# A change to a kernel

A Trainium2 kernel in raw Bass. Each change is traced through the code before it is run; then its result is given, and at the end why.

## The inputs

From the reference program:

~~~python
D_MODEL = 1024
BATCH = 1
SEQ = 256
DEPTH = 2
GRID_W = 64
N_HEADS = 8
KV_HEADS = 2
HEAD_DIM = 64
Q_PER_KV = N_HEADS // KV_HEADS
AXIS_DIM = HEAD_DIM // 2
ROPE_THETA = 10000.0
Q_BLOCK = 128
Q_DIM = N_HEADS * HEAD_DIM
KV_DIM = KV_HEADS * HEAD_DIM
CONV_CH = D_MODEL // 2
CONV_WIDTH = 31
IN_PROJ_DIM = Q_DIM + 2 * KV_DIM + 2 * CONV_CH
MIX_DIM = Q_DIM + CONV_CH
POOL_WINDOWS = (2, 4, 8, 16)
POOL_GROUPS = len(POOL_WINDOWS)
POOL_GC = D_MODEL // POOL_GROUPS
FFN_DIM = 2816
N_EXPERTS = 8
TOP_K = 2
EXPERT_DIM = 3584
PLE_DIM = 256
EPS = 1e-6
kernel_name = "hybrid_attn_conv_pool_moe_encoder"
_drawn_inputs = setup_inputs
def setup_inputs(seed: int = 0) -> dict:
    key = jax.random.key(seed)
    ks = iter(jax.random.split(key, 40))
    n_even = (DEPTH + 1) // 2
    n_odd = DEPTH // 2
    f32 = jnp.float32
    def nrm(shape, scale):
        return jax.random.normal(next(ks), shape, f32) * scale
    def gain(shape):
        return 1.0 + 0.05 * jax.random.normal(next(ks), shape, f32)
    return {
        "x": nrm((BATCH, SEQ, D_MODEL), 1.0),
        "p": nrm((DEPTH, BATCH, SEQ, PLE_DIM), 1.0),
        "norm_mix": gain((DEPTH, D_MODEL)),
        "norm_ffn": gain((DEPTH, D_MODEL)),
        "w_in": nrm((n_even, D_MODEL, IN_PROJ_DIM), D_MODEL ** -0.5),
        "q_norm": gain((n_even, HEAD_DIM)),
        "k_norm": gain((n_even, HEAD_DIM)),
        "conv_w": nrm((n_even, CONV_WIDTH, CONV_CH), CONV_WIDTH ** -0.5),
        "conv_b": nrm((n_even, CONV_CH), 0.02),
        "conv_ln_g": gain((n_even, CONV_CH)),
        "conv_ln_b": nrm((n_even, CONV_CH), 0.02),
        "w_out": nrm((n_even, MIX_DIM, D_MODEL), MIX_DIM ** -0.5),
        "ffn_wg": nrm((n_even, D_MODEL, FFN_DIM), D_MODEL ** -0.5),
        "ffn_wu": nrm((n_even, D_MODEL, FFN_DIM), D_MODEL ** -0.5),
        "ffn_wd": nrm((n_even, FFN_DIM, D_MODEL), FFN_DIM ** -0.5),
        "pool_w": nrm((n_odd, POOL_GROUPS, POOL_GC, POOL_GC), POOL_GC ** -0.5),
        "pool_scale": gain((n_odd, D_MODEL)),
        "router_w": nrm((n_odd, D_MODEL, N_EXPERTS), D_MODEL ** -0.5),
        "moe_wg": nrm((n_odd, N_EXPERTS, D_MODEL, EXPERT_DIM), D_MODEL ** -0.5),
        "moe_wu": nrm((n_odd, N_EXPERTS, D_MODEL, EXPERT_DIM), D_MODEL ** -0.5),
        "moe_wd": nrm((n_odd, N_EXPERTS, EXPERT_DIM, D_MODEL), EXPERT_DIM ** -0.5),
        "ple_norm": gain((DEPTH, D_MODEL)),
        "ple_gate_w": nrm((DEPTH, D_MODEL, D_MODEL), D_MODEL ** -0.5),
        "ple_proj": nrm((DEPTH, PLE_DIM, D_MODEL), PLE_DIM ** -0.5),
    }
def setup_inputs(seed=0):
    import zlib
    import numpy as np
    out = dict(_drawn_inputs(seed))
    spreads = {}
    factors = {'q_norm': 5.538, 'k_norm': 8.0, 'conv_b': 2.82, 'conv_ln_b': 3.522, 'ple_norm': 2.721}
    for name, (base, spread) in spreads.items():
        noise = np.random.default_rng([zlib.crc32(name.encode()), seed]).standard_normal(out[name].shape)
        drawn = base * np.exp(spread * noise) if base else spread * noise
        out[name] = __import__('jax').numpy.asarray(drawn.astype(out[name].dtype))
    for name, factor in factors.items():
        out[name] = (out[name] * factor).astype(out[name].dtype)
    return out
~~~

## The kernel

This version passes the check below. Parts that the changes do not touch are left out, as marked.

~~~python
import concourse.bass as bass
import numpy as np
from concourse import mybir
F32 = mybir.dt.float32
F32R = mybir.dt.float32r
I32 = mybir.dt.int32
U32 = mybir.dt.uint32
ALU = mybir.AluOpType
ACT = mybir.ActivationFunctionType
AX = mybir.AxisListType
P = 128
D = 1024
SEQ = 256
T = SEQ // P
KT = D // P
GRID_W = 64
HEADS, KV_HEADS, HEAD_DIM = 8, 2, 64
# ... lines 18 to 23 left out
FFN = 2816
NE, EF = 8, 3584
PLE = 256
EPS = 1e-6
COLS = 512
ROWS = 4
PIECE = 1024
CHUNK = 4 * PIECE
RING = 7
AHEAD = 4
FREE_AFTER = 4
NOWHERE = -1000.0
C_IDENT, C_IOTA, C_MEAN, C_ONES, C_BEFORE, C_COS, C_SIN, C_END = 0, 128, 256, 384, 512, 640, 704, 768
V_GAINS, V_CONV_W = 0, 6 * KT
V_CONV_B = V_CONV_W + CT * CONV_W
V_LN_G, V_LN_B, V_ROUTER = V_CONV_B + CT, V_CONV_B + 2 * CT, V_CONV_B + 3 * CT
V_END = V_ROUTER + KT * NE
# ... lines 41 to 62 left out
DENSE = dense_chunks()
EXPERT = expert_chunks()
TAIL_GATE = (2, 4, 2)
RAW = (1, 2, 4, 5)
SCALED = (0, 3)
EARLY = 16
DIAGS = 6
ND, NX = len(DENSE), len(EXPERT)
GROUPS = EF // COLS
XP = 4 * NX
ITERS = 2 * NE
FIRST = [sum(c[3] for c in DENSE[:n]) for n in range(ND + 1)]
PB = FIRST[ND]
PT = PB + ITERS * XP
# ... lines 77 to 82 left out
    before = [m for m in range(n) if slot_of(m) == slot_of(n)]
    return FIRST[before[-1] + 1] if before else None
XSLOT = [slot_of(ND + i) for i in range(NX)]
XFILL = [sum(slot_of(m) == XSLOT[i] for m in range(ND)) + 1 + sum(XSLOT[q] == XSLOT[i] for q in range(i))
         for i in range(NX)]
PER = NX // RING
def kernel_program(nc, a, out):
    def sb(name, shape, dt=F32):
        return nc.alloc_sbuf_tensor(name, shape, dt)
    def sem(name):
        return nc.alloc_semaphore(name)
    ring = sb("ring", [P, RING, CHUNK])
    hi_ring = sb("hi_ring", [P, AHEAD, PIECE], F32R)
    lo_ring = sb("lo_ring", [P, AHEAD, PIECE], F32R)
    xT_hi = sb("xT_hi", [P, KT, SEQ], F32R)
    xT_lo = sb("xT_lo", [P, KT, SEQ], F32R)
    mT_hi = sb("mT_hi", [P, KT, SEQ], F32R)
    mT_lo = sb("mT_lo", [P, KT, SEQ], F32R)
    h = sb("h", [P, T, D])
    tok = sb("tok", [P, T, D])
    misc = sb("misc", [P, 2304])
# ... lines 104 to 108 left out
    rw = vec[:, V_ROUTER:V_END].rearrange("p (k e) -> p k e", k=KT)
    ss = sb("ss", [P, 6, T])
    std = sb("std", [P, 6, T])
    rstd = sb("rstd", [P, 6, T])
    eps = sb("eps", [P, 1])
    s_small = sb("s_small", [P, 64])
    rw_hi = sb("rw_hi", [P, KT, NE], F32R)
# ... lines 116 to 121 left out
    ident = cst[:, C_IDENT:C_IOTA]
# ... lines 123 to 156 left out
        return k - DIAGS + 1 if k < EARLY or k >= EARLY + DIAGS else 0
    ln_std = prob[:, 0, 0, :]
    ln_rstd = prob[:, 0, 1, :]
# ... lines 160 to 167 stand in the diff
    y_sb = misc[:, 512:1536]
    pick = misc[:, 1536:1792].rearrange("p (t n) -> p t n", t=T)
    pick_gated = misc[:, 1792:2048].rearrange("p (t n) -> p t n", t=T)
    spread = misc[:, 2048:2304]
    Y = nc.alloc_psum_tensor("Y", [P, 4, 512], F32)
# ... lines 173 to 178 stand in the diff
    slot_in = [sem(f"slot_in{i}") for i in range(RING)]
    hi_done, lo_done, pe_piece = sem("hi_done"), sem("lo_done"), sem("pe_piece")
    small_in, p_in, band_in, scale_in = sem("small_in"), sem("p_in"), sem("band_in"), sem("scale_in")
    x_in = [sem(f"x_in{t}") for t in range(T)]
    eps_set = sem("eps_set")
    h_ready = sem("h_ready")
    warm = sem("warm")
    ss_done, std_done, rstd_done, tok_done = sem("ss_done"), sem("std_done"), sem("rstd_done"), sem("tok_done")
    tr_done, nhi_done, nlo_done = sem("tr_done"), sem("nhi_done"), sem("nlo_done")
    qkv_copied, qk_ss, qk_std, qk_rot = sem("qkv_copied"), sem("qk_ss"), sem("qk_std"), sem("qk_rot")
    qk_tr, qk_tr_copied = sem("qk_tr"), sem("qk_tr_copied")
    sig_done, glu_done, pads_set = sem("sig_done"), sem("glu_done"), sem("pads_set")
    conv_v, diag_a, diag_p, conv_mm_a, conv_mm_p, conv_out = sem("conv_v"), sem("diag_a"), sem("diag_p"), sem("conv_mm_a"), sem("conv_mm_p"), sem("conv_out")
    sc_done, neg_done, exp_done, nrm_done = sem("sc_done"), sem("neg_done"), sem("exp_done"), sem("nrm_done")
    pt_done, pt_copied, o_done, o_hi, o_lo = sem("pt_done"), sem("pt_copied"), sem("o_done"), sem("o_hi"), sem("o_lo")
    mean_mm, cent_done, sq_done, var_mm = sem("mean_mm"), sem("cent_done"), sem("sq_done"), sem("var_mm")
    lnstd_done, lnn_done, silu_c, c_hi, c_lo = sem("lnstd_done"), sem("lnn_done"), sem("silu_c"), sem("c_hi"), sem("c_lo")
# ... lines 196 to 202 stand in the diff
    gath_mm, xhi_done, xlo_done = sem("gath_mm"), sem("xhi_done"), sem("xlo_done")
    xsilu, xmul = sem("xsilu"), sem("xmul")
    at_mm, at_hi, at_lo = sem("at_mm"), sem("at_hi"), sem("at_lo")
    y_out, sp_mm, sp_out, scat_mm, scat_add = sem("y_out"), sem("sp_mm"), sem("sp_out"), sem("scat_mm"), sem("scat_add")
    last_mm, tail_in = sem("last_mm"), sem("tail_in")
    chain_v, chain_a, chain_p = sem("chain_v"), sem("chain_a"), sem("chain_p")
    stored = sem("stored")
    w_in = a["w_in"][0].rearrange("(k p) n -> p k n", p=P)
    def dense_source(name, kind, j, pieces):
        if name == "w_in":
            c0, n = {"col": (0, 512), "kv": (512, 256), "a": (768, 512), "b": (1280, 512)}[kind]
# ... lines 214 to 221 left out
        rows = m[j * ROWS * P:(j * ROWS + pieces) * P, :]
# ... lines 223 to 233 left out
    def _(sp):
# ... lines 235 to 252 left out
        def tail_load(m):
            k0 = sum(TAIL_GATE[:m])
            off = 2 * PIECE if m == 0 else 0
            dst = ring[:, XSLOT[m], off:off + TAIL_GATE[m] * PIECE].rearrange("p (r n) -> p r n", n=D)
            ins = sp.dma_start(dst, a["ple_gate_w"][1, k0 * P:(k0 + TAIL_GATE[m]) * P, :].rearrange("(r p) n -> p r n", p=P))
            if m:
                ins.then_inc(slot_in[XSLOT[m]], 16)
                return
            ins.then_inc(tail_in, 16)
            sp.wait_ge(tail_in, 16)
            load(XSLOT[0], a["ple_proj"][1].rearrange("(r p) n -> p r n", p=P), 2, D)
        expert_loads(0, NE, 0)
        sp.wait_ge(tabs_done, 1)
# ... lines 266 to 288 stand in the diff
                 (qk_gain, a["qk_gain"].broadcast_to([P, QK]))]
        for dst, src in small:
            act.dma_start(dst, src).then_inc(small_in, 16)
        n_small = 16 * 3
        def hi(n, chunk_sem=None, value=None, where=None):
            if chunk_sem is not None:
                act.wait_ge(chunk_sem, value)
            act.activation(hi_ring[:, n % AHEAD, :], where, ACT.Copy).then_inc(hi_done, 1)
        did = [0]
        def hi_upto(last):
            while did[0] <= min(last, PB - 1):
                n = did[0]
                c = max(m for m in range(ND) if FIRST[m] <= n)
                s = slot_of(c)
                if n >= AHEAD:
                    act.wait_ge(pe_piece, n - AHEAD + 1)
                off = (n - FIRST[c]) * PIECE
                hi(n, slot_in[s], 16 * fills_of(c), ring[:, s, off:off + PIECE])
                did[0] += 1
            for q in range(max(did[0] - PB, 0), last - PB + 1):
                act.wait_ge(pe_piece, PB + q - AHEAD + 1)
                hi(PB + q, slot_in[XSLOT[0]], 16 * XFILL[0], ring[:, XSLOT[0], q * PIECE:(q + 1) * PIECE])
                did[0] += 1
        def norm(i):
            act.activation(std[:, i, 0:1], eps[:, 0:1], ACT.Sqrt).then_inc(warm, 1)
            act.wait_ge(warm, i + 1)
# ... lines 315 to 322 stand in the diff
                act.activation(xT_hi[:, k, :], bank[:, k, :], ACT.Copy, scale=gains[:, i, k:k + 1]).then_inc(nhi_done, 1)
        act.wait_ge(eps_set, 1)
# ... lines 325 to 331 stand in the diff
        def diagonals(first, last):
            for k in range(first, min(last, CONV_W)):
                if diag_used(k) > 0:
                    act.wait_ge(conv_mm_a, diag_used(k))
                act.activation(diag_of(3, k), ident, ACT.Copy, scale=conv_w[:, 3, k:k + 1]).then_inc(diag_a, 1)
        diagonals(0, DIAGS)
        hi_upto(11 + AHEAD)
        act.wait_ge(pe_piece, 12)
        act.activation(qk[:, :, 0:512], Y[:, 0:2, :], ACT.Copy).then_inc(qkv_copied, 1)
        hi_upto(13 + AHEAD)
        act.wait_ge(pe_piece, 14)
# ... lines 343 to 351 left out
        for i in range(HEADS + 2):
            diagonals(EARLY + 2 * i, EARLY + 2 * i + 2)
            if i < HEADS:
                act.wait_ge(neg_done, i + 1)
                for t in range(T):
                    act.activation(prob[:, i % 2, t, :], Y[:, i % 2, t * SEQ:(t + 1) * SEQ], ACT.Exp,
                                   bias=s_small[:, 44 + 2 * (i % 2) + t:45 + 2 * (i % 2) + t], scale=HEAD_DIM ** -0.5,
# ... lines 359 to 374 left out
        act.activation(ln_std, G[:, 1, 0:SEQ], ACT.Sqrt, bias=eps[:, 0:1]).then_inc(lnstd_done, 1)
        act.wait_ge(lnn_done, 1)
        for c in range(CT + 1):
            if c < CT:
                act.activation(ln_out[:, c, :], conv[:, c, :], ACT.Silu, bias=ln_b[:, c:c + 1], scale=ln_g[:, c:c + 1]).then_inc(silu_c, 1)
            if c:
                act.wait_ge(silu_c, c)
# ... lines 382 to 403 stand in the diff
                act.wait_ge(fscaled, j + 1)
                act.activation(ffn_act[:, 0:f, :], ffn_act[:, 0:f, :], ACT.Silu).then_inc(fsilu, 1)
            if name == "ffn_wu":
                act.wait_ge(fmul, j + 1)
# ... lines 408 to 433 stand in the diff
            act.wait_ge(gath_mm, value)
            for k in range(KT):
                src = (G[:, 3, :], Y[:, 2, :])[k // 4][:, (k % 4) * P:(k % 4 + 1) * P]
                act.activation(xg_hi[:, k, :], src, ACT.Copy, scale=gains[:, 4, k:k + 1]).then_inc(xhi_done, 1)
        gathered_hi(1)
        def experts(first, last):
            with act.Fori(first, last) as it:
                for q in range(XP):
                    n = q + AHEAD
                    c, nxt = (n // 4) % NX, n // XP
                    act.wait_ge(pe_piece, it * XP + (PB + q + 1))
# ... lines 445 to 473 left out
        with act.Else():
            for s, base, per in ((hi_done, PB + AHEAD, XP), (y_out, 1, 1), (sp_out, 1, 1)):
                act.wait_ge(s, base + NE * per)
                act.sem_inc(s, NE * per)
            act.nop()
        tdid = [AHEAD]
        def tail_upto(last):
            while tdid[0] <= last:
                q = tdid[0]
                c = q // 4
                act.wait_ge(pe_piece, PT + q - AHEAD + 1)
                if q % 4 == 0:
# ... lines 486 to 495 stand in the diff
    @block.vector
    def _(dve):
        chain = [0]
        def link(ins):
            chain[0] += 1
            ins.then_inc(chain_v, 1)
            dve.wait_ge(chain_v, chain[0])
        def lo(n, where):
            dve.tensor_tensor(lo_ring[:, n % AHEAD, :], where, hi_ring[:, n % AHEAD, :].bitcast(F32),
                              ALU.subtract).then_inc(lo_done, 1)
        did = [0]
        def lo_upto(last):
            while did[0] <= last:
                n = did[0]
                dve.wait_ge(hi_done, n + 1)
                if n < PB:
                    c = max(m for m in range(ND) if FIRST[m] <= n)
                    off = (n - FIRST[c]) * PIECE
                    lo(n, ring[:, slot_of(c), off:off + PIECE])
# ... lines 515 to 545 stand in the diff
        dve.tensor_tensor(upad[:, :, PAD:PAD + SEQ], G8[:, 0:4, :], sig_b, ALU.mult).then_inc(glu_done, 1)
        dve.wait_ge(glu_done, 1)
        taps = [(k, c) for k in range(CONV_W) for c in range(2)]
        def tap(n):
            k, c = taps[n]
            if k == 0:
                dve.tensor_scalar(conv[:, c, :], upad[:, c, 0:SEQ], conv_w[:, c, 0:1], conv_b[:, c:c + 1],
                                  ALU.mult, ALU.add).then_inc(conv_v, 1)
# ... lines 554 to 592 left out
        for i in range(HEADS + 2):
# ... lines 594 to 609 left out
            if i >= 3 and i % 2 == 1:
                c = (i - 3) // 2
                dve.wait_ge(o_hi, c + 1)
                dve.tensor_tensor(mT_lo[:, c, :], G[:, c % 2, 0:SEQ], mT_hi[:, c, :].bitcast(F32), ALU.subtract).then_inc(o_lo, 1)
# ... lines 614 to 617 left out
        dve.tensor_tensor(conv, conv, G[:, 0, 0:SEQ].unsqueeze(1).broadcast_to([P, CT, SEQ]), ALU.subtract).then_inc(cent_done, 1)
        lo_upto(14 + AHEAD)
        dve.wait_ge(lnstd_done, 1)
        link(dve.reciprocal(ln_rstd, ln_std))
        dve.tensor_tensor(conv, conv, ln_rstd.unsqueeze(1).broadcast_to([P, CT, SEQ]), ALU.mult).then_inc(lnn_done, 1)
        for c in range(CT):
# ... lines 624 to 640 stand in the diff
            if not name.startswith("ffn"):
# ... lines 642 to 647 stand in the diff
                    dve.wait_ge(flo, j)
                dve.wait_ge(factor_out, 1)
                dve.wait_ge(pe_piece, FIRST[n + 1])
                dve.tensor_tensor(ffn_act[:, 0:pieces, :], G8[:, 0:pieces, :],
                                  factor_row.unsqueeze(1).broadcast_to([P, pieces, SEQ]), ALU.mult).then_inc(fscaled, 1)
            if name == "ffn_wu":
                b = 4 * (j % 2)
                dve.wait_ge(pe_piece, FIRST[n + 1])
                dve.wait_ge(fsilu, j + 1)
                dve.tensor_tensor(ffn_act[:, 0:pieces, :], ffn_act[:, 0:pieces, :], G8[:, 4:4 + pieces, :], ALU.mult).then_inc(fmul, 1)
                dve.wait_ge(fhi, j + 1)
# ... lines 659 to 696 stand in the diff
        gap, ex = rt[:, 46:48], rt[:, 48:50]
        p1, p2, one_more = rt[:, 50:52], rt[:, 52:54], rt[:, 54:56]
        hot1 = rt[:, 56:72].rearrange("p (t e) -> p t e", t=T)
# ... lines 700 to 739 left out
        link(dve.scalar_tensor_tensor(out=rank1, in0=ranks, scalar=-NOWHERE, in1=mask, op0=ALU.add, op1=ALU.mult))
# ... lines 741 to 745 left out
        def gathered_lo(value):
            for k in range(KT):
                dve.wait_ge(xhi_done, value + (k | 3) + 1)
                src = (G[:, 3, :], Y[:, 2, :])[k // 4][:, (k % 4) * P:(k % 4 + 1) * P]
                dve.scalar_tensor_tensor(out=xg_lo[:, k, :], in0=src, scalar=gains[:, 4, k:k + 1],
                                         in1=xg_hi[:, k, :].bitcast(F32), op0=ALU.mult, op1=ALU.subtract).then_inc(xlo_done, 1)
        def picks(it):
            for t in range(T):
                slot = slot_tab[:, t, bass.ds(it, 1)]
# ... lines 755 to 760 stand in the diff
                for q in range(XP):
                    n = q + AHEAD
                    c = (n // 4) % NX
                    dve.wait_ge(hi_done, it * XP + (PB + n + 1))
                    lo(PB + n, ring[:, XSLOT[c], (n % 4) * PIECE:(n % 4 + 1) * PIECE])
                    name, j = EXPERT[q // 4]
                    s = q % 4
                    def at_low(j):
                        dve.wait_ge(at_hi, it * GROUPS + (j + 1))
                        dve.tensor_tensor(aT_lo[:, j % 2, :, :], G[:, 2, :].rearrange("p (f n) -> p f n", f=4),
                                          aT_hi[:, j % 2, :, :].bitcast(F32), ALU.subtract).then_inc(at_lo, 1)
# ... lines 772 to 796 left out
        with dve.Else():
            for s, base, per in ((lo_done, PB + AHEAD, XP), (xlo_done, KT, KT), (scat_add, 1, 4)):
                dve.wait_ge(s, base + NE * per)
                dve.sem_inc(s, NE * per)
            dve.nop()
        dve.wait_ge(scat_add, 4 * ITERS + 1)
        for t in range(T):
            ins = dve.tensor_tensor(h[:, t, :], h[:, t, :], tok[:, t, :], ALU.add)
# ... lines 805 to 811 stand in the diff
                q = tdid[0]
# ... lines 813 to 821 stand in the diff
    def _(pool):
        pool.memset(upad[:, :, 0:PAD], 0.0)
        pool.memset(upad[:, :, PAD + SEQ:], 0.0).then_inc(pads_set, 1)
        pool.wait_ge(small_in, 16 * 3)
        for k in range(CONV_W):
# ... lines 827 to 830 left out
            pool.tensor_scalar(diag_of(2, k), ident, conv_w[:, 2, k:k + 1], None, ALU.mult).then_inc(diag_p, 1)
# ... lines 832 to 834 left out
        pool.memset(tok[:, :, :], 0.0).then_inc(scat_add, 1)
    @block.tensor
    def _(pe):
        def piece(n, last):
            last.then_inc(pe_piece, 1)
        def three(dst, s_hi, s_lo, m_hi, m_lo, start, stop):
            pe.matmul(dst, s_hi, m_hi, start=start, stop=False, skip_group_check=True)
            pe.matmul(dst, s_lo, m_hi, start=False, stop=False, skip_group_check=True)
# ... lines 843 to 859 stand in the diff
                pe.wait_ge(lo_done, n0 + s + 1)
                w_hi, w_lo = piece_at(hi_ring, n0 + s, width), piece_at(lo_ring, n0 + s, width)
                for r in range(per):
                    k = s * per + r
                    for t in range(T):
                        ins = three(dst(t), xT_hi[:, k, t * P:(t + 1) * P], xT_lo[:, k, t * P:(t + 1) * P],
                                    w_hi[:, r, :], w_lo[:, r, :], k == 0, k == KT - 1)
                piece(n0 + s, ins)
            return ins
# ... lines 869 to 880 stand in the diff
                piece(n0 + s, ins)
            return ins
# ... lines 883 to 896 stand in the diff
        cols_tokens(12, 2, lambda t: Y[:, 2 + t, 0:256], 256)
        def conv_taps(first, last):
            for k in range(first, min(last, CONV_W)):
                for c, made, done in ((2, diag_p, conv_mm_p), (3, diag_a, conv_mm_a)):
                    pe.wait_ge(made, k + 1)
                    pe.matmul(G[:, c, 0:SEQ], diag_of(c, k), upad[:, c, k:k + SEQ],
# ... lines 903 to 948 left out
        for c in range(CT):
            ins = pe.matmul(G[:, 0, 0:SEQ], mean_mat, conv[:, c, :], start=(c == 0), stop=(c == CT - 1))
        ins.then_inc(mean_mm, 1)
        rows(14, mT_hi[:, 0, :], mT_lo[:, 0, :], Y, True, False)
        pe.wait_ge(sq_done, 1)
        for c in range(CT):
            ins = pe.matmul(G[:, 1, 0:SEQ], mean_mat, ln_sq[:, c, :], start=(c == 0), stop=(c == CT - 1))
# ... lines 956 to 972 stand in the diff
                if j >= 1:
                    pe.wait_ge(fscaled, j)
                cols_channels(FIRST[n], pieces, 0, COLS * pieces // 4, 1)
# ... lines 976 to 980 left out
            if name == "ffn_wu":
                if j >= 1:
                    pe.wait_ge(fmul, j)
# ... lines 984 to 1010 stand in the diff
            w_hi, w_lo = piece_at(hi_ring, n, 256), piece_at(lo_ring, n, 256)
            for r in range(4):
                g, k = 2 * s + r // 2, 4 * s + r
                pe.wait_ge(nlo_done, KT * 3 + k + 1)
                for t in range(T):
                    ins = three(Y[:, 2 * t + g // 2, (g % 2) * 256:(g % 2 + 1) * 256], xT_hi[:, k, t * P:(t + 1) * P],
# ... lines 1017 to 1026 stand in the diff
        pe.wait_ge(mask_done, 1)
        mask = rt[:, 88:104].rearrange("p (t e) -> p t e", t=T)
        pe.matmul(Y[:, 1, 0:NE], before_mat, mask[:, 0, :], start=True, stop=True)
        pe.matmul(Y[:, 1, NE:2 * NE], before_mat, mask[:, 1, :], start=True, stop=False)
        pe.matmul(Y[:, 1, NE:2 * NE], ones_mat, mask[:, 0, :], start=False, stop=True)
        pe.matmul(Y[:, 2, 0:NE], ones_mat, mask[:, 0, :], start=True, stop=False)
        pe.matmul(Y[:, 2, 0:NE], ones_mat, mask[:, 1, :], start=False, stop=True).then_inc(rank_mm, 1)
# ... lines 1034 to 1047 left out
        def experts(first, last):
            with pe.Fori(first, last) as it:
# ... lines 1050 to 1058 left out
                for i, (name, j) in enumerate(EXPERT):
# ... lines 1060 to 1073 left out
                    bank, free = (0, xsilu) if name == "moe_wg" else (1, xmul)
# ... lines 1075 to 1078 left out
                    for s in range(4):
                        n = PB + 4 * i + s
                        pe.wait_ge(lo_done, it * XP + (n + 1))
                        w_hi, w_lo = piece_at(hi_ring, n, 512), piece_at(lo_ring, n, 512)
# ... lines 1083 to 1105 left out
        with pe.If(n_most > P):
            experts(NE, ITERS)
        with pe.Else():
            pe.wait_ge(pe_piece, PB + NE * XP)
            pe.sem_inc(pe_piece, NE * XP)
            pe.nop()
        pe.wait_ge(xlo_done, ITERS * KT + KT)
        pe.wait_ge(y_out, ITERS + 1)
# ... lines 1114 to 1120 stand in the diff
    c = np.zeros((P, C_END), np.float32)
    c[:, C_IDENT:C_IOTA] = np.eye(P)
    c[:, C_IOTA:C_MEAN] = np.arange(P)[None, :]
# ... lines 1124 to 1132 left out
    bands = np.zeros((4, SEQ, SEQ), np.float32)
# ... lines 1134 to 1139 left out
    bands = bands.reshape(4, T, P, SEQ).transpose(2, 1, 0, 3).reshape(P, -1)
# ... lines 1141 to 1151 left out
def kernel(**inputs):
# ... lines 1153 to 1155 left out
    consts, bands = host_constants()
# ... lines 1157 to 1166 left out
~~~

## The check

Each version is built for the chip and then run in the instruction-level simulator with its race detector on. The run must end, and the outputs must be finite and agree with the reference within bounds. A version can fail by a data race, a semaphore race, a deadlock, NaN or inf, wrong values, a read of memory that it has not written, or a refusal by the build. The simulator fills memory that was never written with NaN and refuses most reads of bytes that still belong to an earlier tile.

## Change 1, to the kernel above

~~~diff
--- before.py
+++ after.py
@@ -160,8 +160,11 @@
     ffn_act = misc[:, 0:1024].rearrange("p (f n) -> p f n", f=4)
     factor_diag = misc[:, 1536:1792].rearrange("p (t n) -> p t n", t=T)
     factor_row = misc[:, 1792:2048]
-    p_tok = [misc[:, at:at + 512].rearrange("p (t n) -> p t n", t=T) for at in (1024, 0)]
-    pT_hi, pT_lo = [mT_hi[:, 0:2, :], mT_hi[:, 4:6, :]], [mT_lo[:, 0:2, :], mT_lo[:, 4:6, :]]
+    p_tok = [[misc[:, at:at + PLE] for at in ats] for ats in ((1024, 1280), (1536, 2048))]
+    def p_views(mT):
+        return [mT[:, 0:2, :].rearrange("p k (t n) -> p k t n", t=T),
+                mT[:, :, P:SEQ].rearrange("p (k b) n -> p k b n", k=2)[:, :, 2:4, :]]
+    pT_hi, pT_lo = p_views(mT_hi), p_views(mT_lo)
     bands = misc[:, 0:2048].rearrange("p (t g n) -> p t g n", t=T, g=4)
     scale_row = misc[:, 0:D]
     x_act = misc[:, 0:512]
@@ -173,6 +176,7 @@
     G = nc.alloc_psum_tensor("G", [P, 4, 512], F32)
     G8 = G[:, :, :].rearrange("p b (k n) -> p (b k) n", k=2)
     Y8 = Y[:, :, :].rearrange("p b (k n) -> p (b k) n", k=2)
+    p_bank = [G8[:, 2:4, :], G8[:, 6:8, :]]
     xg_hi, xg_lo = xT_hi[:, :, 0:P], xT_lo[:, :, 0:P]
     aT_hi = mT_hi[:, :, 0:P].rearrange("p (b f) n -> p b f n", b=2)
     aT_lo = mT_lo[:, :, 0:P].rearrange("p (b f) n -> p b f n", b=2)
@@ -196,7 +200,8 @@
     factor_d, factor_mm, factor_out, fscaled = sem("factor_d"), sem("factor_mm"), sem("factor_out"), sem("fscaled")
     fsilu, fmul, fhi, flo = sem("fsilu"), sem("fmul"), sem("fhi"), sem("flo")
     ptok_tr, p_hi, p_lo, sig_gate, gated = sem("ptok_tr"), sem("p_hi"), sem("p_lo"), sem("sig_gate"), sem("gated")
-    scaled = sem("scaled")
+    scaled, pooled = sem("scaled"), sem("pooled")
+    bank_done = sem("bank_done")
     rw_hi_done, rw_lo_done, logit_mm, route_v, gap_exp = sem("rw_hi_done"), sem("rw_lo_done"), sem("logit_mm"), sem("route_v"), sem("gap_exp")
     mask_done, rank_mm, tabs_done = sem("mask_done"), sem("rank_mm"), sem("tabs_done")
     pick_done = sem("pick_done")
@@ -266,23 +271,23 @@
         n_most = sp.value_load(most[0:1, 0:1])
         with sp.If(n_most > P):
             expert_loads(NE, ITERS, NE)
-            sp.wait_ge(lo_done, PT + 4 * (1 - RING))
-            tail_load(0)
+            for m in range(len(TAIL_GATE)):
+                sp.wait_ge(lo_done, PT + 4 * (m + 1 - RING))
+                tail_load(m)
         with sp.Else():
-            sp.wait_ge(lo_done, PB + NE * XP + 4 * (1 - RING))
-            tail_load(0)
+            for m in range(len(TAIL_GATE)):
+                sp.wait_ge(lo_done, PB + NE * XP + 4 * (m + 1 - RING))
+                tail_load(m)
             for s in range(RING):
                 i0 = XSLOT.index(s)
-                sp.wait_ge(slot_in[s], 16 * (XFILL[i0] - 1 + PER * NE + (s == XSLOT[0])))
+                sp.wait_ge(slot_in[s], 16 * (XFILL[i0] - 1 + PER * NE + (s in XSLOT[:len(TAIL_GATE)])))
                 sp.sem_inc(slot_in[s], 16 * PER * NE)
             sp.nop()
-        for m in (1, 2):
-            sp.wait_ge(lo_done, PT + 4 * (m - RING + 1))
-            tail_load(m)
-        for t in range(T):
-            sp.wait_ge(gated, 1 + t)
-            sp.dma_start(out[0].rearrange("(t p) d -> p t d", p=P)[:, t, :], h[:, t, :]).then_inc(stored, 16)
-        sp.wait_ge(stored, 16 * T)
+        out_rows = out[0].rearrange("(t p) d -> p t d", p=P)
+        for t, c0, c1, n in ((0, 0, D, 2), (1, 0, 512, 3), (1, 512, D, 4)):
+            sp.wait_ge(gated, n)
+            sp.dma_start(out_rows[:, t, c0:c1], h[:, t, c0:c1]).then_inc(stored, 16)
+        sp.wait_ge(stored, 16 * 3)
     @block.scalar
     def _(act):
         small = [(cst[:, :], a["consts"]), (vec[:, :], a["vectors"]),
@@ -315,8 +320,8 @@
             for t in range(T):
                 act.wait_ge(h_ready, T * i + t + 1) if i else act.wait_ge(x_in[t], 16)
                 act.activation(tok[:, t, :], h[:, t, :], ACT.Square, accum_out=ss[:, i, t:t + 1]).then_inc(ss_done, 1)
-            act.wait_ge(ss_done, T * (i + 1))
-            act.activation(std[:, i, :], ss[:, i, :], ACT.Sqrt, bias=eps[:, 0:1], scale=1.0 / D).then_inc(std_done, 1)
+                act.wait_ge(ss_done, T * i + t + 1)
+                act.activation(std[:, i, t:t + 1], ss[:, i, t:t + 1], ACT.Sqrt, bias=eps[:, 0:1], scale=1.0 / D).then_inc(std_done, 1)
         def norm_hi(i, bank=G8):
             for k in range(KT):
                 act.wait_ge(tr_done, KT * i + (k | 1) + 1)
@@ -325,7 +330,7 @@
         norm(0)
         hi_upto(AHEAD - 1)
         act.wait_ge(small_in, n_small)
-        norm_hi(0)
+        norm_hi(0, Y8)
         hi_upto(7 + AHEAD)
         act.wait_ge(pe_piece, 8)
         act.activation(sig_b, G8[:, 4:8, :], ACT.Sigmoid).then_inc(sig_done, 1)
@@ -382,22 +387,25 @@
                 act.activation(mT_hi[:, 3 + c, :], ln_out[:, c - 1, :], ACT.Copy).then_inc(c_hi, 1)
                 hi_upto(13 + c + AHEAD)
         hi_upto(21 + AHEAD)
-        norm_hi(1)
+        norm_hi(1, Y8)
         norm(1)
         hi_upto(FIRST[7] - 1 + AHEAD)
         act.wait_ge(factor_mm, 1)
         act.activation(factor_row, Y[:, 0, 0:SEQ], ACT.Copy).then_inc(factor_out, 1)
         def p_high(i):
             act.wait_ge(ptok_tr, i + 1)
-            act.activation(pT_hi[i], G8[:, 2:4, :], ACT.Copy).then_inc(p_hi, 1)
+            act.activation(pT_hi[i], p_bank[i].rearrange("p k (t n) -> p k t n", t=T), ACT.Copy).then_inc(p_hi, 1)
         last_group = max(c[2] for c in DENSE if c[0] == "ffn_wg")
-        act.dma_start(p_tok[0], a["p"][0, 0].rearrange("(t p) n -> p t n", p=P)).then_inc(p_in, 16)
+        for i in range(2):
+            for t in range(T):
+                act.dma_start(p_tok[i][t], a["p"][i, 0, t * P:(t + 1) * P, :]).then_inc(p_in, 16)
         for n in range(6, ND):
             name, _, j, pieces = DENSE[n]
             if not name.startswith("ffn"):
                 continue
             if (name, j) == ("ffn_wd", last_group):
                 p_high(0)
+                p_high(1)
             hi_upto(FIRST[n + 1] - 1 + AHEAD)
             f = pieces if name != "ffn_wd" else 0
             if name == "ffn_wg":
@@ -408,26 +416,31 @@
                 b = 4 * (j % 2)
                 act.activation(mT_hi[:, b:b + f, :], ffn_act[:, 0:f, :], ACT.Copy).then_inc(fhi, 1)
         def gate(i, norm_i, gate_end):
-            act.wait_ge(pe_piece, gate_end)
-            act.wait_ge(rstd_done, norm_i + 1)
-            for t in range(T):
-                act.activation(tok[:, t, :], Y[:, 2 * t:2 * t + 2, :].rearrange("p b n -> p (b n)"), ACT.Sigmoid,
-                               scale=rstd[:, norm_i, t:t + 1]).then_inc(sig_gate, 1)
+            act.wait_ge(rstd_done, T * (norm_i + 1))
+            for b in range(2 * T):
+                if b < 2 * T - 1:
+                    act.wait_ge(bank_done, 3 * (2 + i) + b + 1)
+                else:
+                    act.wait_ge(pe_piece, gate_end)
+                act.activation(tok[:, b // 2, (b % 2) * 512:(b % 2 + 1) * 512], Y[:, b, :], ACT.Sigmoid,
+                               scale=rstd[:, norm_i, b // 2:b // 2 + 1]).then_inc(sig_gate, 1)
         g0 = [n for n in range(ND) if DENSE[n][0] == "proj0"][0]
         norm_hi(2, Y8)
+        act.dma_start(bands, a["bands"].rearrange("p (t g n) -> p t g n", t=T, g=4)).then_inc(band_in, 16)
         hi_upto(FIRST[g0 + 1] - 1 + AHEAD)
         norm(2)
+        hi_upto(FIRST[g0 + 3] - 3 + AHEAD)
+        gate(0, 2, FIRST[g0 + 3])
+        norm(3)
         hi_upto(FIRST[g0 + 3] - 1 + AHEAD)
-        gate(0, 2, FIRST[g0 + 3])
-        act.dma_start(bands, a["bands"].rearrange("p (t g n) -> p t g n", t=T, g=4)).then_inc(band_in, 16)
-        norm(3)
+        act.activation(rw_hi[:, :, :], rw, ACT.Copy).then_inc(rw_hi_done, 1)
         norm_hi(3)
         act.wait_ge(tr_done, 4 * KT)
         act.dma_start(scale_row, a["pool_scale"][0:1, :].broadcast_to([P, D])).then_inc(scale_in, 16)
-        hi_upto(PB - 1 + AHEAD)
-        act.activation(rw_hi[:, :, :], rw, ACT.Copy).then_inc(rw_hi_done, 1)
+        hi_upto(PB - 2 + AHEAD)
         norm_hi(4)
         norm(4)
+        hi_upto(PB - 1 + AHEAD)
         act.wait_ge(route_v, 1)
         act.activation(rt[:, 48:50], rt[:, 46:48], ACT.Exp).then_inc(gap_exp, 1)
         def gathered_hi(value):
@@ -486,10 +499,9 @@
                     act.wait_ge(slot_in[XSLOT[c]], 16 * (XFILL[c] + PER * ITERS))
                 hi(PT + q, None, None, ring[:, XSLOT[c], (q % 4) * PIECE:(q % 4 + 1) * PIECE])
                 tdid[0] += 1
-        act.dma_start(p_tok[1], a["p"][1, 0].rearrange("(t p) n -> p t n", p=P)).then_inc(p_in, 16)
-        p_high(1)
+        tail_upto(4)
+        norm_hi(5, Y8)
         tail_upto(5)
-        norm_hi(5, Y8)
         norm(5)
         tail_upto(9)
         gate(1, 5, PT + 10)
@@ -515,31 +527,31 @@
                 else:
                     lo(n, ring[:, XSLOT[0], (n - PB) * PIECE:(n - PB + 1) * PIECE])
                 did[0] += 1
-        def factor(i):
-            dve.wait_ge(std_done, i + 1)
-            dve.reciprocal(rstd[:, i, :], std[:, i, :]).then_inc(rstd_done, 1)
+        def factor(i, t):
+            dve.wait_ge(std_done, T * i + t + 1)
+            dve.reciprocal(rstd[:, i, t:t + 1], std[:, i, t:t + 1]).then_inc(rstd_done, 1)
         def norm(i):
-            factor(i)
-            dve.wait_ge(rstd_done, i + 1)
             for t in range(T):
+                factor(i, t)
+                dve.wait_ge(rstd_done, T * i + t + 1)
                 dve.tensor_scalar(tok[:, t, :], h[:, t, :], rstd[:, i, t:t + 1], None, ALU.mult).then_inc(tok_done, 1)
         def norm_lo(i, bank=G8):
             for k in range(KT):
                 dve.wait_ge(nhi_done, KT * i + (k | 1) + 1)
                 dve.scalar_tensor_tensor(out=xT_lo[:, k, :], in0=bank[:, k, :], scalar=gains[:, i, k:k + 1],
                                          in1=xT_hi[:, k, :].bitcast(F32), op0=ALU.mult, op1=ALU.subtract).then_inc(nlo_done, 1)
-        def add_rows(i):
+        def add_rows(i, use=None, end=None):
             for t in range(T):
+                if use is not None:
+                    dve.wait_ge(bank_done, 3 * use + 2) if t == 0 else dve.wait_ge(pe_piece, end)
                 dve.tensor_tensor(h[:, t, :], h[:, t, :], Y[:, 2 * t:2 * t + 2, :].rearrange("p b n -> p (b n)"),
                                   ALU.add).then_inc(h_ready, 1)
             dve.wait_ge(h_ready, T * (i + 1))
         dve.memset(eps[:, :], EPS).then_inc(eps_set, 1)
-        for t in range(T):
-            dve.wait_ge(x_in[t], 16)
+        norm(0)
         dve.sem_inc(h_ready, T)
-        norm(0)
-        lo_upto(AHEAD - 1)
-        norm_lo(0)
+        lo_upto(1)
+        norm_lo(0, Y8)
         lo_upto(7 + AHEAD)
         dve.wait_ge(pads_set, 1)
         dve.wait_ge(sig_done, 1)
@@ -624,17 +636,19 @@
             dve.wait_ge(c_hi, c + 1)
             dve.tensor_tensor(mT_lo[:, 4 + c, :], ln_out[:, c, :], mT_hi[:, 4 + c, :].bitcast(F32), ALU.subtract).then_inc(c_lo, 1)
             lo_upto(14 + c + AHEAD)
+        lo_upto(19 + AHEAD)
+        add_rows(1, 0, 22)
+        norm_lo(1, Y8)
         lo_upto(21 + AHEAD)
-        dve.wait_ge(pe_piece, 22)
-        add_rows(1)
-        norm_lo(1)
-        factor(1)
-        dve.wait_ge(rstd_done, 2)
+        for t in range(T):
+            factor(1, t)
+        dve.wait_ge(rstd_done, T * 2)
         for t in range(T):
             dve.tensor_scalar(factor_diag[:, t, :], ident, rstd[:, 1, t:t + 1], None, ALU.mult).then_inc(factor_d, 1)
         def p_low(i):
             dve.wait_ge(p_hi, i + 1)
-            dve.tensor_tensor(pT_lo[i], G8[:, 2:4, :], pT_hi[i].bitcast(F32), ALU.subtract).then_inc(p_lo, 1)
+            dve.tensor_tensor(pT_lo[i], p_bank[i].rearrange("p k (t n) -> p k t n", t=T), pT_hi[i].bitcast(F32),
+                              ALU.subtract).then_inc(p_lo, 1)
         last_group = max(c[2] for c in DENSE if c[0] == "ffn_wg")
         for n in range(6, ND):
             name, _, j, pieces = DENSE[n]
@@ -642,6 +656,9 @@
                 continue
             if (name, j) == ("ffn_wd", last_group):
                 p_low(0)
+                p_low(1)
+                lo_upto(FIRST[n + 1] - 3 + AHEAD)
+                continue
             lo_upto(FIRST[n + 1] - 1 + AHEAD)
             if name == "ffn_wg":
                 if j:
@@ -659,38 +676,47 @@
                 dve.tensor_tensor(mT_lo[:, b:b + pieces, :], ffn_act[:, 0:pieces, :], mT_hi[:, b:b + pieces, :].bitcast(F32),
                                   ALU.subtract).then_inc(flo, 1)
         g0 = [n for n in range(ND) if DENSE[n][0] == "proj0"][0]
-        dve.wait_ge(pe_piece, FIRST[g0])
-        for t in range(T):
+        for t in range(T):
+            dve.wait_ge(bank_done, 3 * 1 + 2) if t == 0 else dve.wait_ge(pe_piece, FIRST[g0])
             dve.scalar_tensor_tensor(out=h[:, t, :], in0=Y[:, 2 * t:2 * t + 2, :].rearrange("p b n -> p (b n)"),
                                      scalar=rstd[:, 1, t:t + 1], in1=h[:, t, :], op0=ALU.mult, op1=ALU.add).then_inc(h_ready, 1)
         dve.wait_ge(h_ready, T * 3)
         def gate(i):
-            for t in range(T):
-                dve.wait_ge(sig_gate, T * i + t + 1)
-                link(dve.tensor_tensor(tok[:, t, :], tok[:, t, :], G[:, 2 * t:2 * t + 2, :].rearrange("p b n -> p (b n)"), ALU.mult))
-                ins = dve.tensor_tensor(h[:, t, :], h[:, t, :], tok[:, t, :], ALU.add)
-                ins.then_inc(gated if i else h_ready, 1)
+            for b in range(2 * T):
+                t, c = b // 2, slice((b % 2) * 512, (b % 2 + 1) * 512)
+                dve.wait_ge(sig_gate, 2 * T * i + b + 1)
+                link(dve.tensor_tensor(tok[:, t, c], tok[:, t, c], G[:, b, :], ALU.mult))
+                ins = dve.tensor_tensor(h[:, t, c], h[:, t, c], tok[:, t, c], ALU.add)
+                if i:
+                    ins.then_inc(gated, 1)
+                elif b % 2:
+                    ins.then_inc(h_ready, 1)
+        lo_upto(FIRST[g0] - 1 + AHEAD)
         norm_lo(2, Y8)
         lo_upto(FIRST[g0 + 1] - 1 + AHEAD)
-        factor(2)
-        lo_upto(FIRST[g0 + 3] - 1 + AHEAD)
+        for t in range(T):
+            factor(2, t)
+        lo_upto(FIRST[g0 + 3] - 3 + AHEAD)
         gate(0)
         dve.wait_ge(h_ready, T * 4)
         norm(3)
-        norm_lo(3)
-        lo_upto(PB - 1 + AHEAD)
+        lo_upto(FIRST[g0 + 3] - 1 + AHEAD)
         dve.wait_ge(rw_hi_done, 1)
         dve.tensor_tensor(rw_lo[:, :, :], rw, rw_hi[:, :, :].bitcast(F32), ALU.subtract).then_inc(rw_lo_done, 1)
-        dve.wait_ge(pe_piece, PB)
+        norm_lo(3)
         dve.wait_ge(scale_in, 16)
-        for t in range(T):
-            dve.tensor_tensor(tok[:, t, :], Y[:, 2 * t:2 * t + 2, :].rearrange("p b n -> p (b n)"), scale_row, ALU.mult).then_inc(scaled, 1)
-        dve.wait_ge(scaled, T)
-        for t in range(T):
-            dve.tensor_tensor(h[:, t, :], h[:, t, :], tok[:, t, :], ALU.add).then_inc(h_ready, 1)
+        for s in range(2):
+            c = slice(s * 512, (s + 1) * 512)
+            dve.wait_ge(pe_piece, PB - 1 + s)
+            for t in range(T):
+                dve.tensor_tensor(tok[:, t, c], Y[:, 2 * t + s, :], scale_row[:, c], ALU.mult).then_inc(scaled, 1)
+            for t in range(T):
+                dve.wait_ge(scaled, T * s + t + 1)
+                dve.tensor_tensor(h[:, t, c], h[:, t, c], tok[:, t, c], ALU.add).then_inc(h_ready if s else pooled, 1)
         norm_lo(4)
-        factor(4)
-        dve.wait_ge(rstd_done, 5)
+        for t in range(T):
+            factor(4, t)
+        dve.wait_ge(rstd_done, T * 5)
         logit = rt[:, 0:16].rearrange("p (t e) -> p t e", t=T)
         best = rt[:, 16:32].rearrange("p (t e) -> p t e", t=T)
         idxf = rt[:, 32:36].rearrange("p (t e) -> p t e", t=T)
@@ -755,6 +781,7 @@
                 dve.tensor_scalar(pick[:, t, :], iota, slot, rstd[:, 4, t:t + 1], ALU.is_equal, ALU.mult).then_inc(pick_done, 1)
                 dve.tensor_scalar(pick_gated[:, t, :], iota, slot, gate_tab[:, t, bass.ds(it, 1)], ALU.is_equal, ALU.mult).then_inc(pick_done, 1)
         picks(0)
+        lo_upto(PB - 1 + AHEAD)
         gathered_lo(0)
         def experts(first, last):
             with dve.Fori(first, last) as it:
@@ -805,7 +832,6 @@
         link(ins)
         dve.wait_ge(last_mm, 1)
         add_rows(5)
-        p_low(1)
         tdid = [AHEAD]
         def tail_upto(last):
             while tdid[0] <= last:
@@ -813,9 +839,11 @@
                 dve.wait_ge(hi_done, PT + q + 1)
                 lo(PT + q, ring[:, XSLOT[q // 4], (q % 4) * PIECE:(q % 4 + 1) * PIECE])
                 tdid[0] += 1
+        tail_upto(4)
+        norm_lo(5, Y8)
         tail_upto(5)
-        norm_lo(5, Y8)
-        factor(5)
+        for t in range(T):
+            factor(5, t)
         tail_upto(9)
         gate(1)
     @block.gpsimd
@@ -843,17 +871,18 @@
             return pe.matmul(dst, s_hi, m_lo, start=False, stop=stop, skip_group_check=True)
         def norm(i, bank=G8):
             src = h if i in RAW else tok
-            if bank is Y8:
-                pe.wait_ge(h_ready, T * (i + 1))
-            for t in range(T):
-                if i in RAW:
-                    pe.wait_ge(h_ready, T * i + t + 1)
-                else:
-                    pe.wait_ge(tok_done, T * SCALED.index(i) + t + 1)
-                for k in range(KT):
-                    ins = pe.transpose(bank[:, k, t * P:(t + 1) * P], src[:, t, k * P:(k + 1) * P], ident)
-                    if t == T - 1:
-                        ins.then_inc(tr_done, 1)
+            for half in range(2):
+                for t in range(T):
+                    if i == 4 and half == 0:
+                        pe.wait_ge(pooled, t + 1)
+                    elif i in RAW:
+                        pe.wait_ge(h_ready, T * i + t + 1)
+                    else:
+                        pe.wait_ge(tok_done, T * SCALED.index(i) + t + 1)
+                    for k in range(half * KT // 2, (half + 1) * KT // 2):
+                        ins = pe.transpose(bank[:, k, t * P:(t + 1) * P], src[:, t, k * P:(k + 1) * P], ident)
+                        if t == T - 1:
+                            ins.then_inc(tr_done, 1)
         def cols_tokens(n0, pieces, dst, width):
             per = PIECE // width
             for s in range(pieces):
@@ -869,12 +898,13 @@
         def cols_channels(n0, pieces, bank0, width, i):
             per = PIECE // width
             tiles = width // P
-            pe.wait_ge(nlo_done, KT * (i + 1))
             for s in range(pieces):
                 pe.wait_ge(lo_done, n0 + s + 1)
                 w_hi, w_lo = piece_at(hi_ring, n0 + s, width), piece_at(lo_ring, n0 + s, width)
                 for r in range(per):
                     k = s * per + r
+                    if bank0 == 0:
+                        pe.wait_ge(nlo_done, KT * i + k + 1)
                     for f in range(tiles):
                         ins = three(G8[:, 2 * bank0 + f, :], w_hi[:, r, f * P:(f + 1) * P], w_lo[:, r, f * P:(f + 1) * P],
                                     xT_hi[:, k, :], xT_lo[:, k, :], k == 0 and f % 2 == 0, k == KT - 1)
@@ -883,14 +913,29 @@
         def rows(n, s_hi, s_lo, bank, first, last):
             pe.wait_ge(lo_done, n + 1)
             w_hi, w_lo = hi_ring[:, n % AHEAD, :], lo_ring[:, n % AHEAD, :]
+            if len(s_hi.shape) == 2:
+                s_hi, s_lo = (s.rearrange("p (t n) -> p t n", t=T) for s in (s_hi, s_lo))
             for t in range(T):
                 for c in range(2):
-                    ins = three(bank[:, 2 * t + c, :], s_hi[:, t * P:(t + 1) * P], s_lo[:, t * P:(t + 1) * P],
+                    ins = three(bank[:, 2 * t + c, :], s_hi[:, t, :], s_lo[:, t, :],
                                 w_hi[:, c * 512:(c + 1) * 512], w_lo[:, c * 512:(c + 1) * 512], first, last)
             piece(n, ins)
             return ins
+        def last_rows(n, tiles, bank):
+            for u in range(2):
+                pe.wait_ge(lo_done, n + u + 1)
+            for t in range(T):
+                for u, (s_hi, s_lo) in enumerate(tiles):
+                    w_hi, w_lo = hi_ring[:, (n + u) % AHEAD, :], lo_ring[:, (n + u) % AHEAD, :]
+                    for c in range(2):
+                        ins = three(bank[:, 2 * t + c, :], s_hi[:, t * P:(t + 1) * P], s_lo[:, t * P:(t + 1) * P],
+                                    w_hi[:, c * 512:(c + 1) * 512], w_lo[:, c * 512:(c + 1) * 512], False, u == 1)
+                        if u and (t, c) != (T - 1, 1):
+                            ins.then_inc(bank_done, 1)
+                    if t == T - 1:
+                        piece(n + u, ins)
         pe.wait_ge(small_in, 16 * 3)
-        norm(0)
+        norm(0, Y8)
         cols_channels(0, 4, 0, 512, 0)
         cols_channels(4, 4, 2, 512, 0)
         cols_tokens(8, 4, lambda t: Y[:, t, :], 512)
@@ -956,17 +1001,19 @@
         ins.then_inc(var_mm, 1)
         for e in range(1, 4):
             rows(14 + e, mT_hi[:, e, :], mT_lo[:, e, :], Y, False, False)
-        for e in range(4, 8):
+        for e in range(4, 6):
             pe.wait_ge(c_lo, e - 3)
-            rows(14 + e, mT_hi[:, e, :], mT_lo[:, e, :], Y, False, e == 7)
+            rows(14 + e, mT_hi[:, e, :], mT_lo[:, e, :], Y, False, False)
+        pe.wait_ge(c_lo, 4)
+        last_rows(20, [(mT_hi[:, e, :], mT_lo[:, e, :]) for e in (6, 7)], Y)
         def p_transposes(i):
-            pe.wait_ge(p_in, 16 * (i + 1))
+            pe.wait_ge(p_in, 16 * 2 * T)
             for k in range(2):
                 for t in range(T):
-                    ins = pe.transpose(G8[:, 2 + k, t * P:(t + 1) * P], p_tok[i][:, t, k * P:(k + 1) * P], ident)
+                    ins = pe.transpose(p_bank[i][:, k, t * P:(t + 1) * P], p_tok[i][t][:, k * P:(k + 1) * P], ident)
             ins.then_inc(ptok_tr, 1)
         last_group = max(c[2] for c in DENSE if c[0] == "ffn_wg")
-        norm(1)
+        norm(1, Y8)
         for n in range(6, ND):
             name, _, j, pieces = DENSE[n]
             if name == "ffn_wg":
@@ -984,27 +1031,35 @@
                 cols_channels(FIRST[n], pieces, 2, COLS * pieces // 4, 1)
             if name == "ffn_wd":
                 if j == last_group:
-                    p_transposes(0)
+                    for i in range(2):
+                        p_transposes(i)
                 pe.wait_ge(factor_out, 1)
                 pe.wait_ge(flo, j + 1)
+                if j == last_group:
+                    b = 4 * (j % 2)
+                    last_rows(FIRST[n], [(mT_hi[:, b + f, :], mT_lo[:, b + f, :]) for f in range(2)], Y)
+                    continue
                 for f in range(pieces):
                     b = 4 * (j % 2) + f
-                    rows(FIRST[n] + f, mT_hi[:, b, :], mT_lo[:, b, :], Y, j == 0 and f == 0, j * COLS + (f + 1) * P == FFN)
+                    rows(FIRST[n] + f, mT_hi[:, b, :], mT_lo[:, b, :], Y, j == 0 and f == 0, False)
         def ple(i, norm_i, first):
-            pe.wait_ge(p_lo, i + 1)
-            for k in range(2):
-                rows(first + k, pT_hi[i][:, k, :], pT_lo[i][:, k, :], G, k == 0, k == 1)
+            pe.wait_ge(p_lo, 2)
+            rows(first, pT_hi[i][:, 0], pT_lo[i][:, 0], G, True, False)
             norm(norm_i, Y8)
+            rows(first + 1, pT_hi[i][:, 1], pT_lo[i][:, 1], G, False, True)
             pe.wait_ge(nlo_done, KT * (norm_i + 1))
+            for k in range(KT - 2):
+                rows(first + 2 + k, xT_hi[:, k, :], xT_lo[:, k, :], Y, k == 0, False)
+            last_rows(first + KT, [(xT_hi[:, k, :], xT_lo[:, k, :]) for k in (KT - 2, KT - 1)], Y)
+        ple(0, 2, FIRST[[n for n in range(ND) if DENSE[n][0] == "proj0"][0]])
+        pe.wait_ge(band_in, 16)
+        for t in range(T):
+            pe.wait_ge(tok_done, T + t + 1)
             for k in range(KT):
-                rows(first + 2 + k, xT_hi[:, k, :], xT_lo[:, k, :], Y, k == 0, k == KT - 1)
-        ple(0, 2, FIRST[[n for n in range(ND) if DENSE[n][0] == "proj0"][0]])
-        pe.wait_ge(tok_done, T * 2)
-        pe.wait_ge(band_in, 16)
-        for k in range(KT):
-            for t in range(T):
-                ins = pe.matmul(G8[:, k, :], tok[:, t, k * P:(k + 1) * P], bands[:, t, k // 2, :], start=(t == 0), stop=(t == T - 1))
-            ins.then_inc(tr_done, 1)
+                ins = pe.matmul(G8[:, k, :], tok[:, t, k * P:(k + 1) * P], bands[:, t, k // 2, :],
+                                start=(t == 0 and k % 2 == 0), stop=(t == T - 1), skip_group_check=True)
+                if t == T - 1:
+                    ins.then_inc(tr_done, 1)
         for s in range(2):
             n = FIRST[ND - 1] + s
             pe.wait_ge(lo_done, n + 1)
@@ -1017,10 +1072,11 @@
                                 xT_lo[:, k, t * P:(t + 1) * P], w_hi[:, r, :], w_lo[:, r, :], k % 4 == 0, k % 2 == 1)
             piece(n, ins)
         norm(4)
-        pe.wait_ge(nlo_done, KT * 5)
         pe.wait_ge(rw_lo_done, 1)
-        for t in range(T):
-            for k in range(KT):
+        pe.wait_ge(h_ready, T * 5)
+        for k in range(KT):
+            pe.wait_ge(nlo_done, KT * 4 + k + 1)
+            for t in range(T):
                 ins = three(Y[:, 0, t * NE:(t + 1) * NE], xT_hi[:, k, t * P:(t + 1) * P], xT_lo[:, k, t * P:(t + 1) * P],
                             rw_hi[:, k, :], rw_lo[:, k, :], t == 0 and k == 0, k == KT - 1)
         ins.then_inc(logit_mm, 1)
@@ -1114,7 +1170,6 @@
         pe.wait_ge(sp_out, ITERS + 1)
         pe.wait_ge(scat_add, 4 * ITERS + 1)
         scatter([Y[:, b, :] for b in range(4)]).then_inc(last_mm, 1)
-        p_transposes(1)
         ple(1, 5, PT)
     block.__exit__(None, None, None)
 def host_constants():
~~~

### Trace

1. Hunks, in order.
 - Views: `p_tok` becomes four pieces of misc (1024, 1280; 1536, 2048). `pT_*[1]` becomes the second halves of mT slots 2, 3, 6, 7. `p_bank` is G banks 1 and 3.
 - Semaphores: `pooled`, `bank_done`.
 - SP: all tail loads move inside If/Else, and the output goes out in three stores.
 - ACT: `std_done` per t, norms 0 and 1 read Y8, four p loads, `p_high(1)` early, per-bank `gate`, bands load earlier, `rw_hi` moved.
 - DVE: matching per-t factor, split `add_rows`, per-bank gate, pooled add by column halves, `lo_upto` calls moved.
 - PE: `norm` by halves, per-k `nlo_done` waits, `last_rows`, pooling loop t-outer, router loop k-outer, `p_transposes(1)` moved up.

2. Start. DVE drops its `x_in` waits. Does `norm(0)` read h unloaded? `factor(0, t)` waits `std_done` t+1. ACT raises that after `act.wait_ge(x_in[t], 16)`, so h[t] has landed. ACT squares into tok[1] while DVE writes tok[0]: disjoint. PE waits `tok_done` 1, 2 and transposes into Y. The piece 8 matmuls write Y banks 0 and 1, but pieces 0..3 wait `nlo_done` 1..8 first, so both readers of Y8 are done.

3. `lo_upto(1)` then `norm_lo(0, Y8)`: can PE starve? Piece 0 needs lo 1 and piece 1 needs lo 2. Piece 2 needs lo 3, which follows norm_lo, and norm_lo needs only ACT (`hi_upto(3)`, then norm_hi) and the transposes. No cycle.

4. `last_rows(20, ...)`. It waits lo_done 21 and 22. DVE reaches lo 21 at c=3; hi 21 waits pe_piece 18, met by rows 14..17. lo 22 and 23 wait pe_piece 19 and 20, met by rows 18 and 19. `bank_done` rises for (0,0), (0,1), (1,0), three per use. `add_rows(1, 0, 22)` waits 2 for banks 0, 1 and pe_piece 22 for banks 2, 3. Each last matmul carries one increment only.

5. `norm(1, Y8)` by halves. Half 0, t=0 waits h_ready 3 and writes Y banks 0, 1 while DVE may read banks 2, 3. Half 1 follows h_ready 4. tr_done rises at t=1 for k=0..7 in order, and norm_hi waits (k|1)+1, so a whole bank is finished before it is read. The factor matmul into Y bank 0 is in left-out lines after `cols_channels`, whose first call waits all eight `nlo_done`.

6. p loads. `p_tok[1][0]` at 1536 covers `factor_diag`: is it still read? ACT issues the loads after `factor_mm` 1. `factor_row` is 1792:2048 and `ffn_act` 0:1024, both clear. Four DMAs give p_in 64, and PE waits 16*2*T = 64. Any earlier use of misc 2048:2304 would be in left-out lines.

7. p_bank. Last group j=5 has two pieces: wg uses G8[0:2] (bank 0), wu G8[4:6] (bank 2). The transposes take banks 1 and 3, last read by group 4; PE passed fscaled 5 and fmul 5. `p_high` writes slots 0, 1 and the halves of 2, 3, 6, 7. Group 5 keeps slots 4, 5, and groups 3 and 4 were consumed by earlier PE instructions before ptok_tr. No overlap.

8. Call F=FIRST[g0]. DVE does `lo_upto(F+1)`: hi F+1 waits pe_piece F-2, already met. Then bank_done 5 and pe_piece F. last_rows(F-2) needs lo_done F, present. ple(0) runs rows(F), norm(2), rows(F+1), all with lo at hand. lo F+2 and F+3 need pe_piece F-1 and F. `rows(first + 2)` follows nlo_done 24. The ending pieces are F+8 and F+9, so gate_end = F+10 fits.

9. Bands DMA overwrites misc 0:2048 after `norm_hi(2, Y8)`. That waited tr_done 24, which follows h_ready 6. DVE raised h_ready 6 after every read of ffn_act and factor_row, and the p transposes precede on PE. Closed.

10. Gate 0. ACT waits bank_done 7, 8, 9, then pe_piece. DVE waits sig_gate 1..4, reads G bank b, and raises h_ready after odd b: 7, 8. The b=0 addition precedes on VectorE, whose queue the Trainium skill's PSUM page calls strict FIFO, and the `link` wait of b=1 lies between. norm(3) gives tok_done 3, 4, matching `T + t + 1`.

11. Pooling with t outer: does a start clear a partial sum? `start=(t == 0 and k % 2 == 0)` clears each bank once; odd k finds clear bits and overwrites; t=1 adds. The Trainium skill's PSUM page allows this idiom for disjoint columns. The old code's start on each k was safe only because each group ended first; the new flags fit the new order.

12. Pooled add. PE s=0 writes banks 0 and 2, s=1 banks 1 and 3. DVE at pe_piece PB-1 reads Y[2t], columns 0:512, the same banks. `pooled` 1, 2 release k=0..3 of norm(4); h_ready 9, 10 release k=4..7. The router writes Y bank 0 after h_ready 10. Its sole start is t=0, k=0; t=1 has clear bits. ACT squares into tok[t] after h_ready 9+t, past DVE's reads of it.

13. Pieces around PB: hi PB+1 waits pe_piece PB-2 (complete), PB+2 waits PB-1, PB+3 waits PB. ACT did norm_hi(3) before PB+2, so PE can reach PB-1. DVE's lo PB+2 and PB+3 precede `gathered_lo(0)`, and PE needs them only in experts.

14. Tail loads. Slot m's last expert chunk is read once lo_done is PT+4(m+1-7): -24, -20, -16. All precede the lookahead pieces, so no deadlock on tail 0. Else: slots XSLOT[0..2] wait one more fill, then sem_inc 16*PER*NE gives 16*(XFILL+PER*ITERS), ACT's value. Each tail fill follows ACT's earlier wait on that slot through hi and lo. No ambiguous increment.

15. Does pT[1] survive the experts? `aT_*` and `xg_*` use columns 0:P; pT[1] is columns P:SEQ. Further aliases would be in left-out lines. rows(PT) writes all G banks after xlo_done, y_out, sp_out and scat_add at final values; act and multiply reads fed y. A three-free-dimension view in tensor_tensor fits the 3-D patterns the Trainium skill names for that layout.

16. Tail order: rows(PT) uses lookahead lo; hi PT+4 waits pe_piece PT+1; hi PT+5 waits PT+2, after norm(5), whose h_ready 11, 12 DVE gave before `tail_upto(4)`. bank_done 10..12, sig_gate 5..8 and gated 2, 3, 4 match. No cycle.

17. Counters whose scale changed (among them `std_done`, `rstd_done`, now two per norm) match in all printed waits; any wait in left-out lines, such as before pool's memset of tok, is not visible. The riskiest new access is the long-lived pT[1] beside aT, closed by `mT[:, :, P:SEQ]` against `mT_hi[:, :, 0:P]`. The forecast is a pass.

Verdict before the run: it passes the check (chance of passing: 83 in 100).

### Result

The version passed the check.

## Why change 1 passed

A near version failed with a data race:

~~~text
PsumBankConflict: PSUM bank conflict (core 0): PE WRITE(G) and the earlier Activation READ(G) both use PSUM bank 7, partitions 0-31, and nothing orders them: the earlier instruction is Activation instruction #216 and engine PE is only synchronized with Activation instructions through #215.
Prior Instruction I-931 : ACT Activation wait:S[ptok_tr]>=2 out=[dt.float32r@mT_hi_set+640:[[2048, 128], [1024, 2], [256, 2], [1, 128]]] in=[dt.float32@G_set+1536:[[2048, 128], [1, 512]], 0, 1, 0] func=ActivationFunctionType.Copy  update:S[p_hi]++1
[cut]
~~~

From that version to this one:

~~~diff
--- before.py
+++ after.py
@@ -1044,5 +1044,5 @@
                     rows(FIRST[n] + f, mT_hi[:, b, :], mT_lo[:, b, :], Y, j == 0 and f == 0, False)
         def ple(i, norm_i, first):
-            pe.wait_ge(p_lo, i + 1)
+            pe.wait_ge(p_lo, 2)
             rows(first, pT_hi[i][:, 0], pT_lo[i][:, 0], G, True, False)
             norm(norm_i, Y8)
@@ -1058,5 +1058,5 @@
             for k in range(KT):
                 ins = pe.matmul(G8[:, k, :], tok[:, t, k * P:(k + 1) * P], bands[:, t, k // 2, :],
-                                start=(t == 0 and k % 2 == 0), stop=(t == T - 1))
+                                start=(t == 0 and k % 2 == 0), stop=(t == T - 1), skip_group_check=True)
                 if t == T - 1:
                     ins.then_inc(tr_done, 1)
~~~

The easiest place to break is the first G write after both p tiles are transposed early. `p_bank[1]` is G bank 3. ACT's `p_high(1)` and DVE's `p_low(1)` read it while PE goes on through `last_rows` into `ple(0, ...)`. There `rows(first, ..., G, True, False)` writes all four G banks, and tile 1's reads must already be over.

`pe.wait_ge(p_lo, 2)` ensures that. The second `p_lo` comes from `p_low(1)` itself, which waited for `p_hi` 2, so both readers of bank 3 have completed. By the code, `p_lo` 1 proves only `p_high(0)` and `p_low(0)`.

The near version had `pe.wait_ge(p_lo, i + 1)`, which is 1 in `ple(0, ...)`. Its message names the reader: input `G_set+1536`, waiting for `ptok_tr` 2 and updating `p_hi`, with PE synchronized only through Activation #215, not #216. The PE writer is not printed; it is likely `rows(first, ...)`. The message calls the unordered pair a bank conflict. The PSUM page gives the chip's rule: two engines may not be in one bank and quadrant at once.

The other changed line adds `skip_group_check=True` to the pooling matmuls. Its effect alone was not run.

The trace in hindsight. The forecast was right. The deciding guard is missing, however: step 7 checks the transposes into banks 1 and 3 but stops before the next G write, and step 8 passes `rows(F)` with "all with lo at hand" without quoting `pe.wait_ge(p_lo, 2)`. Step 17 names the pT[1] and aT overlap as the riskiest access instead. The recounted waits hold: `bank_done` 2, 5, 7 to 9 and 10 to 12, `h_ready` 9 and 10 for norm 4, and tail thresholds of PT minus 24, 20 and 16. Steps 5, 6, 15 and 17 leaned on left-out lines; the pass settles those for this check only. Step 11 reasons about the start flags soundly but does not mention `skip_group_check=True`.

To carry over. When a second tile's PSUM staging is moved ahead of an existing consumer, check that the next PE write to those banks waits for the last reader of every staged tile, not only for the tile it is about to use.
